# A change to a kernel

A Trainium2 kernel in raw Bass. Each change is traced through the code before it is run; then its result is given, and at the end why.

## The inputs

From the reference program:

~~~python
D_MODEL = 1024
BATCH = 1
SEQ = 256
DEPTH = 2
GRID_W = 64
CTX_LEN = 256
NORM_EPS = 1e-6
RW_HEAD_DIM = 64
RW_DIM = D_MODEL // 2
RW_HEADS = RW_DIM // RW_HEAD_DIM
RW_LORA_W = 32
RW_LORA_A = 32
RW_LORA_G = 96
RW_GN_EPS = 64e-5
RW_COLS = 3 * RW_DIM + 2 * RW_LORA_W + 2 * RW_LORA_A + RW_LORA_G
RW_SPLITS = (RW_DIM, 2 * RW_DIM, 3 * RW_DIM, 3 * RW_DIM + 2 * RW_LORA_W, 3 * RW_DIM + 2 * RW_LORA_W + 2 * RW_LORA_A)
MB_HEAD_DIM = 64
MB_DIM = D_MODEL // 2
MB_HEADS = MB_DIM // MB_HEAD_DIM
MB_GROUPS = 2
MB_STATE = 128
MB_CONV = 5
MB_CHUNK = 128
MB_XBC = MB_DIM + 2 * MB_GROUPS * MB_STATE
MB_COLS = MB_DIM + MB_XBC + 2 * MB_HEADS
MB_SPLITS = (MB_DIM, MB_DIM + MB_XBC)
MIX_IN = RW_COLS + MB_COLS
MIX_OUT = RW_DIM + MB_DIM
NA_HEAD_DIM = 64
NA_HEADS = D_MODEL // NA_HEAD_DIM
NA_KH = 8
NA_KW = 16
NA_QB = 16
NA_KB = 32
D_FF = 2816
N_EXPERTS = 8
TOP_K = 2
CONV_WIDTH = 3
D_CONV = 512
N_DIFF_HEADS = 4
DIFF_QK_DIM = 64
DIFF_V_DIM = 128
N_FOURIER_GROUPS = 8
def setup_inputs(seed=0):
    out = dict(first_inputs(seed))
    for name, value in second_inputs(seed + 1).items():
        if name != "x":
            out[name + "_2"] = value
    return out
def setup_inputs(seed=0):
    import zlib
    import numpy as np
    out = dict(_drawn_inputs(seed))
    spreads = {}
    factors = {'rw_w_up': 5.039,
     'rw_k_k': 2.896,
     'rw_k_a': 2.956,
     'rw_gn_w': 5.097,
     'rw_gn_b': 19.76,
     'mb_conv_b': 4.258,
     'mb_d': 4.603,
     'mb_norm_w': 2.811,
     'na_rpb': 27.257,
     'moe_router_b': 17.977,
     'ctx_2': 3.707,
     'ada_b_2': 5.807,
     'lambda_qk_2': 8.0,
     'subln_g_2': 8.0}
    for name, (base, spread) in spreads.items():
        noise = np.random.default_rng([zlib.crc32(name.encode()), seed]).standard_normal(out[name].shape)
        drawn = base * np.exp(spread * noise) if base else spread * noise
        out[name] = jnp.asarray(drawn.astype(out[name].dtype))
    for name, factor in factors.items():
        out[name] = (out[name] * factor).astype(out[name].dtype)
    return out
~~~

## The kernel

This version passes the check below. Parts that the changes do not touch are left out, as marked.

~~~python
import math
from contextlib import ExitStack
import numpy as np
import concourse.bass as bass
from concourse import mybir
F32 = mybir.dt.float32
ALU = mybir.AluOpType
ACT = mybir.ActivationFunctionType
AX = mybir.AxisListType
P = 128
D = 1024
KT = D // P
TC = 256
TL = 256
T = TC + TL
NCH = T // P
# ... lines 17 to 19 left out
RW = 512
# ... lines 21 to 26 left out
FT = FF // P
# ... lines 28 to 41 left out
RING = 6
SLOT = FT * P
# ... lines 44 to 60 left out
ROWS = [("mb_dt_bias", 16), ("mb_a_log", 16), ("mb_d", 8), ("moe_router_b", 8), ("lambda_qk_2", 256)]
# ... lines 62 to 69 left out
CONSTS = [("ident", 128), ("mean", 128), ("head", 128), ("upper", 128), ("upper_in", 128),
          ("lower", 128), ("lower_in", 128), ("diag16", 128), ("off32", 128), ("off64", 128),
          ("off128", 128), ("decay_f", 258), ("decay_b", 258), ("cs128", 256), ("dft_c", 512),
          ("dft_s", 512), ("cos", 256), ("sin", 256), ("turn", 128), ("win", 64), ("out_win", 64),
          ("first", 64), ("ones", 128), ("count", 128), ("heads", 128), ("one", 64)]
CO, NCONST = offsets(CONSTS)
EARLY = CO["head"]
# ... lines 77 to 82 stand in the diff
def constants():
    i = np.arange(P)[:, None]
    t = np.arange(P)[None, :]
    c = {}
    c["ident"] = i == t
    c["mean"] = np.full((P, P), 1.0 / D)
    c["ones"] = np.ones((P, P))
# ... lines 90 to 109 left out
    half = 16
# ... lines 111 to 130 left out
def plan_slots(w):
    slots, first = [], {}
    def add(name, source, k0, kt, cols):
        first[name] = len(slots)
# ... lines 135 to 140 left out
    add("zg", win, 0, KT, by(ZG0, RW))
# ... lines 142 to 172 left out
    def did(self, engine, *names):
        self.count[engine] = self.count.get(engine, 0) + 1
        for name in names:
            assert (engine, name) not in self.values, (engine, name)
            self.values[engine, name] = self.count[engine]
        return 1
    def at(self, engine, name):
        return 1 if self.known is None else self.known[engine, name]
# ... lines 181 to 187 left out
def build(nc, w, out, counts, stop="end"):
    did, at, now = counts.did, counts.at, counts.now
    PE, AC, VE, GP = "tensor", "scalar", "vector", "gpsimd"
    PEM, ACM, VEM = "tensor, experts", "scalar, experts", "vector, experts"
    slots, first = plan_slots(w)
    with ExitStack() as ctx:
# ... lines 194 to 198 left out
        def cut(t, start, *dims):
            n = int(np.prod(dims))
            ap = t[:, start:start + n]
            if len(dims) == 2:
                ap = ap.rearrange("p (a b) -> p a b", a=dims[0])
            if len(dims) == 3:
                ap = ap.rearrange("p (a b c) -> p a b c", a=dims[0], b=dims[1])
            if len(dims) == 4:
                ap = ap.rearrange("p (a b c d) -> p a b c d", a=dims[0], b=dims[1], c=dims[2])
            return ap
        consts, cols, rows = sb("consts", NCONST), sb("cols", NCOL), sb("rows", NROW)
        h_t, a_t, mix_t = sb("h", KT * T), sb("a", KT * T), sb("mix", KT * T)
        hT, aT, mix = (cut(t, 0, KT, T) for t in (h_t, a_t, mix_t))
        ring_t = sb("ring", RING * SLOT)
# ... lines 213 to 216 left out
        small = sb("small", 800)
        arena = sb("arena", 15872)
        bank = [ctx.enter_context(nc.psum_tensor(f"bank{b}", [P, 512], F32))[:, :] for b in range(8)]
# ... lines 220 to 223 left out
        def row(name, n):
            return rows[:, ROW[name]:ROW[name] + n]
# ... lines 226 to 233 left out
        pe_done, act_done, vec_done = sem("pe_done"), sem("act_done"), sem("vec_done")
        pool_done = sem("pool_done")
        pe_moe, ac_moe, ve_moe = sem("pe_moe"), sem("ac_moe"), sem("ve_moe")
        chunk_full = [sem(f"chunk_full{i}") for i in range(CHUNKS)]
        m_full = [sem(f"m_full{i}") for i in range(MRING)]
        router_in = sem("router_in")
        router_w = cut(sb("router", 64), 0, KT, NE)
        block_info = ctx.enter_context(nc.sbuf_tensor("block_info", [1, 16], mybir.dt.int32))[:, :]
        ctx2_in, bias_in, up_in, again_in, stored = (
# ... lines 243 to 250 stand in the diff
        ADA_COLS = 2048
        ada_rows = ring_t[0:98, 16384:16896]
        ada_first = [ring_t[:, ADA_COLS * k:ADA_COLS * k + ADA_COLS] for k in range(KT)]
        ada_pair = cut(h_t, 0, 2, ADA_COLS)
        xpad = cut(arena, 0, 8, 2, TC + 4)
        xb = cut(arena, 4160, 8, T)
        xt = cut(arena, 8256, NCH, RW)
        bt = cut(arena, 10304, NCH, 256)
        zg = cut(arena, 11328, NCH, RW)
# ... lines 260 to 265 left out
        dt_raw, dtv, a_tok, cs, ecs, sp1 = (cut(small, 64 * i, NCH, 2, 8) for i in range(6))
        a_neg, etot, dcs = small[:, 384:400], small[:, 400:408], small[:, 408:416]
        ss_m, rs_m = cut(small, 416, NCH, 2), cut(small, 424, NCH, 2)
# ... lines 269 to 275 left out
        mu0, mu0g, mug, less_ka = small[:, 660:673], small[:, 673:674], small[:, 674:676], small[:, 676:680]
        kk_sq = [ring_t[:, o:o + T] for o in (2048, 7680, 10496, 13312)]
        kk_var = ring_t[:, 4864:4864 + T]
        sig = [cut(ring_t, 5632, NCH, RW), cut(ring_t, 14080, NCH, RW)]
        ic = [cut(ring_t, 8448, 4, T), cut(h_t, 0, 4, T)]
        kd = [cut(ring_t, 11264, 4, T), cut(ring_t, 0, 4, T)]
        yt = cut(ring_t, 2048, NCH, RW)
# ... lines 283 to 289 left out
        of.update({f"ring {i}": ring_t for i in range(1, 6)})
# ... lines 291 to 327 left out
        negmax, esum, rsum = (cut(small, 32 * i, 16, 2) for i in range(3))
# ... lines 329 to 337 left out
        m_slots = [ring_t[:, MCOLS * i:MCOLS * i + MCOLS] for i in range(12)]
# ... lines 339 to 341 left out
        lg, gates, ge, rank, chosen = (cut(small, 16 * i, 2, NE) for i in range(5))
        cmp_, cm2 = cut(small, 80, 2, NE, NE), cut(small, 208, 2, NE, NE)
        mx, sm = small[:, 336:338], small[:, 338:340]
        place = cut(small, 340, 2, NE)
        over, order = small[:, 356:372], small[:, 372:388]
        posb, gateb = cut(small, 388, 2, 14), cut(small, 416, 2, 14)
        which, w_pick, info = cut(small, 444, EXTRA, 16), cut(small, 524, EXTRA, 16), small[:, 604:620]
        place_past = cut(small, 620, 2, 2, NE)
# ... lines 350 to 358 left out
        neg2, sum2, rec2 = (cut(small, 300 + 16 * i, 8, 2) for i in range(3))
        ratio2, ss2, scale2 = (small[:, 348 + 8 * i:356 + 8 * i] for i in range(3))
        rt = cut(arena, 12296, 2, TL)
        pd = cut(arena, 12808, 2, T)
        lamv = small[:, 0:8]
        lprod = cut(small, 16, 4, 64)
# ... lines 365 to 370 left out
        CENTRED = {st: hT if st == 13 else aT for st in (5, 6, 7, 8, 9, 10, 11, 12, 13)}
        SQUARES = {st: aT if st in (0, 1, 2, 4) else mix for st in range(14)}
# ... lines 373 to 375 left out
        def _(sy):
# ... lines 377 to 390 left out
            def load(s):
# ... lines 392 to 394 left out
                else:
                    sy.wait_ge(pe_done, at(PE, ("slot", old)))
                sy.dma_start(slot(s), slots[s][2]).then_inc(w_full[s % RING], 16)
# ... lines 398 to 414 left out
            while s < len(slots):
# ... lines 416 to 454 left out
                if s == first["moe"]:
                    for old in range(s - RING, s):
                        sy.wait_ge(pe_done, at(PE, ("slot", old)))
# ... lines 458 to 498 left out
        def _(pe):
            mm = nc.tensor.matmul
            def full(s):
                pe.wait_ge(w_full[s % RING], filled(s))
                return slot(s)
# ... lines 504 to 517 left out
            def keep_busy(n):
                for _ in range(n):
                    mm(bank[7][:, 0:256], ident, const("cs128", 256), start=True, stop=True,
                       skip_group_check=True)
            def normed(st, k):
                pe.wait_ge(act_done, at(AC, ("norm", st, k, 1)))
            def product(name, s0, n_slots, rhs, sl, banks, before, of=None, then=None):
                n = sl.stop - sl.start
                j = 0
                for s in range(s0, s0 + n_slots):
                    ws = full(s)
                    for t in range(2):
# ... lines 530 to 532 left out
                        for k in range(KT):
                            if j == 0 and of is not None:
                                normed(of, k)
                            i = mm(bank[b][:, 0:n], ws[:, k, t * P:t * P + P], rhs[:, k, sl],
                                   start=(k == 0), stop=(k == KT - 1))
                        marks = [(name, j)] + ([("slot", s)] if t else [])
# ... lines 539 to 544 left out
            def ada_tiles(k, ws, first_k, last_k):
                for t in range(4):
                    i = mm(bank[7][32 * t:32 * t + 2, :], csil[:, 0, k, :], ws[:, 512 * t:512 * t + 512],
                           start=first_k, stop=last_k, skip_group_check=True)
                return i
            def ada_turned(r):
                pe.wait_ge(act_done, at(AC, ("ada rows", r)))
                pick = ident[0:98, :].rearrange("p (t c) -> p t c", c=32)[:, :, 0:2]
                for q in range(4):
                    i = mm(bank[6][:, 8 * q:8 * q + 8], ada_rows[:, q * P:q * P + P], pick,
                           start=True, stop=True, skip_group_check=True)
# ... lines 556 to 563 left out
                ins.then_inc(pe_done, did(PE, ("ada pair", u)))
            pe.wait_ge(consts_in, 16)
            squares_in(0, slice(0, T))
            pe.wait_ge(vec_done, at(VE, "ada bank"))
            pe.wait_ge(act_done, at(AC, ("cond", 3)))
            for k in range(KT):
                pe.wait_ge(ada_in[k], 16)
# ... lines 571 to 594 stand in the diff
                for m in range(sources):
                    i = nc.tensor.transpose(bank[b][:, m * P:m * P + P], src(m), ident)
                i.then_inc(pe_done, did(PE, name))
            def rkv_tile(n, ks=range(KT)):
                s, m = first["rkv"] + n // 2, 96 if RKV[n] == 13 else P
                ws = full(s)
                for k in ks:
                    i = mm(bank[RKV_BANK[n]][0:m, :], ws[:, k, n % 2 * P:n % 2 * P + m], aT[:, k, :],
                           start=(k == 0), stop=(k == KT - 1), skip_group_check=True)
                if k == KT - 1:
                    i.then_inc(pe_done, did(PE, ("rkv", n), *([("slot", s)] if n % 2 else [])))
            def turned_x(c):
# ... lines 607 to 614 stand in the diff
            pe.wait_ge(act_done, at(AC, ("xb", 5)))
            turned_b(0)
            turned_b(1)
            pe.wait_ge(act_done, at(AC, ("xb", 7)))
            for g in range(2):
                for c in range(NCH):
                    cs_ = slice(c * P, c * P + P)
                    i = mm(bank[g][:, c * P:c * P + P], xb[:, 4 + g, cs_], xb[:, 6 + g, cs_],
                           start=True, stop=True, skip_group_check=True)
# ... lines 624 to 634 left out
            for c in range(NCH):
                for d in range(2):
                    i = mm(bank[6][:, 16 * c + 8 * d:16 * c + 8 * d + 8],
                           const("upper_in" if d == 0 else "lower_in"), a_tok[:, c, d, :],
                           start=True, stop=True, skip_group_check=True)
            i.then_inc(pe_done, did(PE, "cs"))
            u = 0
            for d in range(2):
                for step in range(NCH):
# ... lines 644 to 650 left out
                    for h in range(8):
                        i = mm(bank[h // 4][:, (h % 4) * P:(h % 4) * P + P],
                               a_tok[:, c, d, h:h + 1].broadcast_to([P, P]),
                               const("upper_in" if d == 0 else "lower_in"),
                               start=True, stop=True, skip_group_check=True)
# ... lines 656 to 664 left out
                    if u == 6:
                        pe.wait_ge(vec_done, at(VE, ("mods", 1)))
                        pe.wait_ge(act_done, at(AC, ("kk sq", 3)))
                        for j in range(4):
                            i = mm(bank[6][32 * j:32 * j + 32, :], const("head")[:, 48:80], kk_sq[j],
                                   start=True, stop=True, skip_group_check=True)
# ... lines 671 to 673 left out
                    if step:
                        for g in range(2):
                            i = mm(bank[3][:, 256 * g:256 * g + 256], xb[:, 6 + g, cs_],
                                   st_m[:, 256 * g:256 * g + 256], start=True, stop=True,
                                   skip_group_check=True)
                        i.then_inc(pe_done, did(PE, ("y off", u)))
                    pe.wait_ge(vec_done, at(VE, ("mt", u)))
                    for h in range(8):
                        i = mm(bank[2][:, h * HD:h * HD + HD], mt[:, h, :],
                               xdt[:, c, h * HD:h * HD + HD], start=True, stop=True,
                               skip_group_check=True)
                    i.then_inc(pe_done, did(PE, ("y diag", u)))
                    pe.wait_ge(vec_done, at(VE, ("xd2", u)))
                    for g in range(2):
                        i = mm(bank[4][:, 256 * g:256 * g + 256], bt[:, c, g * P:g * P + P],
                               xd2[:, 256 * g:256 * g + 256], start=True, stop=True,
                               skip_group_check=True)
# ... lines 691 to 703 left out
            def upwards(n):
# ... lines 705 to 712 left out
                for d in range(2):
                    ws, as_ = slice(32 * d, 32 * d + 32), slice(64 + 32 * d, 96 + 32 * d)
                    mm(bank[d], llw[ws, ns], upw[ws, :], start=True, stop=True
# ... lines 716 to 764 left out
            def grams(u):
                pe.wait_ge(act_done, at(AC, ("bkt", u)))
                pe.wait_ge(vec_done, at(VE, ("ar r", u)))
                for jj in range(2):
                    for banks, src in (((6, 1), bh), ((0, 5), kh)):
                        for q in range(2):
                            hp = slice(64 * q, 64 * q + 64)
                            i = mm(bank[banks[q]][:, 256 * jj:256 * jj + 256], src[hp, jj, :],
                                   ar[u % 2][hp, jj, :], start=True, stop=True, skip_group_check=True)
                i.then_inc(pe_done, did(PE, ("grams", u)))
            def grams_a(u):
                pe.wait_ge(vec_done, at(VE, ("bb", u, 1)))
                for jj in range(2):
                    for q in range(2):
                        hp = slice(64 * q, 64 * q + 64)
                        i = mm(bank[(6, 1)[q]][:, P * jj:P * jj + P], ar[u % 2][hp, jj, 0:P],
                               bh[hp, jj, :], start=True, stop=True, skip_group_check=True)
                i.then_inc(pe_done, did(PE, ("A", u)))
            def two(b, o, lhs, rhs):
                for m in range(2):
                    i = mm(bank[b][:, o + P * m:o + P * m + P], lhs[:, m, :], rhs[:, m, :],
                           start=True, stop=True, skip_group_check=True)
# ... lines 787 to 814 left out
            for u, (d, c, pg) in enumerate(UNITS):
# ... lines 816 to 845 left out
                for jj in range(2):
                    mm(bank[0][:, P * jj:P * jj + P], ar[u % 2][:, jj, 0:P],
                       sin_[u % 2][:, jj, :], start=True, stop=False,
                       skip_group_check=True)
                    for q in range(2):
                        h = 4 * pg + 2 * jj + q
                        i = mm(bank[0][:, P * jj + HD * q:P * jj + HD * q + HD],
                               kb[u % 2][:, 2 * q + jj, 0:P],
                               vt[:, c, h * HD:h * HD + HD],
                               start=False, stop=True, skip_group_check=True)
# ... lines 856 to 868 left out
                for jj in range(2):
                    mm(bank[5][:, P * jj:P * jj + P], ar[u % 2][:, jj, P:2 * P],
                       sin_[u % 2][:, jj, :], start=(jj == 0), stop=False, skip_group_check=True)
                    for q in range(2):
                        h = 4 * pg + 2 * jj + q
                        mm(bank[5][:, P * jj + HD * q:P * jj + HD * q + HD],
                           kb[u % 2][:, 2 * q + jj, P:2 * P], vt[:, c, h * HD:h * HD + HD],
                           start=False, stop=False, skip_group_check=True)
# ... lines 877 to 879 left out
                for jj in range(2):
                    for q in range(2):
                        i = mm(bank[0][:, P * jj + HD * q:P * jj + HD * q + HD],
                               half_of(TD, 0, q, 1)[:, jj, :], xs[:, jj, HD * q:HD * q + HD],
                               start=True, stop=True, skip_group_check=True)
# ... lines 885 to 888 left out
                for jj in range(2):
                    j = 2 * pg + jj
                    mm(bank[6][:, P * jj:P * jj + P], bkt[u % 2][:, jj, :], us[:, jj, :],
                       start=True, stop=False, skip_group_check=True)
                    i = mm(bank[6][:, P * jj:P * jj + P], bkt[u % 2][:, 2 + jj, :],
                           vt[:, c, j * P:j * P + P], start=False, stop=True,
                           skip_group_check=True)
                i.then_inc(pe_done, did(PE, ("s", u)))
                for jj in range(2):
                    for q in range(2):
                        i = mm(bank[5][:, P * jj + HD * q:P * jj + HD * q + HD],
                               bb[u % 2][:, 2 * q + jj, P:2 * P], us[:, jj, HD * q:HD * q + HD],
                               start=False, stop=True, skip_group_check=True)
                i.then_inc(pe_done, did(PE, ("y", u)))
            def mix_part(j, ks):
                sl = first["mix_out"] + j // 2
                ws = full(sl)
                for k in ks:
# ... lines 907 to 909 left out
                    i = mm(bank[MIX_BANKS[j % 5]], ws[:, k, j % 2 * P:j % 2 * P + P], src,
                           start=(k == 4), stop=(k == 3), skip_group_check=True)
                if ks[-1] == 3:
                    i.then_inc(pe_done, did(PE, ("mix out", j), *([("slot", sl)] if j % 2 else [])))
# ... lines 914 to 928 left out
            def sum_up(g):
                for q in QUADS_OF[g]:
# ... lines 931 to 933 left out
                    for t in range(4):
                        n = 4 * q + t
                        pe.wait_ge(vec_done, at(VE, ("chunk", 2 * n + 1)))
                        i = mm(bank[ROWS_BANK][32 * t:32 * t + 32, :], const("one", 64)[:, 31 - m:63 - m],
                               sums[n % SUMS].rearrange("p s n -> p (s n)"), start=(m == 0), stop=(m == 5),
                               skip_group_check=True)
# ... lines 940 to 947 left out
            for j in range(FT):
                for i_, kind in enumerate(("ffn1", "ffn3")):
                    s = first[kind, j // 2]
                    ws = full(s)
# ... lines 952 to 954 left out
                    for k in range(KT):
                        if j == 0 and i_ == 0:
                            normed(1, k)
                        i = mm(bank[2 * t + i_], ws[:, k, t * P:t * P + P], aT[:, k, :],
                               start=(k == 0), stop=(k == KT - 1))
                    i.then_inc(pe_done, did(PE, (kind, "tile", j), *([("slot", s)] if t else [])))
# ... lines 961 to 965 left out
            for n in range(KT):
                s = first["ffn2"] + n
                ws = full(s)
                if n >= 4:
                    pe.wait_ge(vec_done, at(VE, ("ffn res", n - 4)))
                for k in range(FT):
                    i = mm(bank[2 + n % 4], ws[:, k, :], G[:, k, :], start=(k == 0), stop=(k == FT - 1))
                i.then_inc(pe_done, did(PE, ("ffn out", n), ("slot", s)))
# ... lines 974 to 982 left out
            product("q1", first["qkv"], 4, aT, LAT, [1, 2],
# ... lines 984 to 986 left out
            product("k1", first["qkv"] + 4, 4, aT, slice(0, T), [1, 2],
                    lambda j: pe.wait_ge(act_done, at(AC, ("k1", j))))
            n = 0
            for half in range(4):
                s = first["qkv"] + 8 + half
                ws = full(s)
                for c in range(NCH):
# ... lines 994 to 998 left out
                    i.then_inc(pe_done, did(PE, ("v1", n), *([("slot", s)] if c == 3 else [])))
# ... lines 1000 to 1063 left out
            ws = router_w
            for c in range(2):
                for k in range(KT):
                    if c == 0:
                        normed(3, k)
                    i = mm(bank[1][:, 8 * c:8 * c + 8], aT[:, k, TC + c * P:TC + c * P + P],
                           ws[:, k, :], start=(k == 0), stop=(k == KT - 1), skip_group_check=True)
            i.then_inc(pe_done, did(PE, "router"))
            for n in range(4):
                c, f0 = n // 2, 4 * (n % 2)
                for m in range(4):
                    i = nc.tensor.transpose(bank[2 + n][:, m * P:m * P + P],
                                            aT[:, f0 + m, TC + c * P:TC + c * P + P], ident)
                i.then_inc(pe_done, did(PE, ("atok", n)))
            pe.wait_ge(vec_done, at(VE, "chosen"))
            mm(bank[6][:, 0:8], const("upper"), chosen[:, 0, :], start=True, stop=True,
               skip_group_check=True)
            mm(bank[6][:, 8:16], const("upper"), chosen[:, 1, :], start=True, stop=False,
               skip_group_check=True)
            mm(bank[6][:, 8:16], const("ones"), chosen[:, 0, :], start=False, stop=True,
               skip_group_check=True)
            for c in range(2):
                i = mm(bank[6][:, 16:24], const("ones"), chosen[:, c, :], start=(c == 0),
                       stop=(c == 1), skip_group_check=True)
# ... lines 1088 to 1091 left out
            def gather():
                for g in range(GROUPS_OF):
                    for c in range(2):
                        for q in range(4):
                            i = mm(bank[4 * (g // 2)][32 * q:32 * q + 32, 256 * (g % 2):256 * (g % 2) + 256],
                                   pm[:, c, 32 * g:32 * g + 32], by_tile(atok[:, c, :], q),
                                   start=(c == 0), stop=(c == 1), skip_group_check=True)
                return i
            def outputs_back():
                for half in range(2):
                    for g in range(GROUPS_OF):
                        for q in range(4):
                            tq = slice(32 * q, 32 * q + 32)
                            i = mm(bank[q][:, 256 * half:256 * half + 256], yp[tq, g, P * half:P * half + P],
                                   pgt[tq, g, :], start=(g == 0), stop=(g == GROUPS_OF - 1),
                                   skip_group_check=True)
# ... lines 1108 to 1111 left out
            def expert_block(e, mark):
# ... lines 1113 to 1123 left out
                for p in range(2):
                    for k in range(KT):
                        ws = [landed(16 * p + 2 * k + i) for i in range(2)]
                        for g in range(GROUPS_OF):
# ... lines 1128 to 1134 left out
                            for i_ in range(2):
                                b = bank[UP_BANKS[p][2 * g + i_]]
                                for t in range(4):
                                    i = mm(b[32 * t:32 * t + 32, 0:PART], ac_[:, g, 32 * k:32 * k + 32],
                                           by_tile(ws[i_], t), start=(k == 0),
                                           stop=(k == KT - 1), skip_group_check=True)
# ... lines 1141 to 1144 left out
                for n, (p, c) in enumerate(DOWN):
                    ws = landed(32 + n)
                    for g in range(GROUPS_OF):
# ... lines 1148 to 1152 left out
                        for q in range(4):
                            i = mm(bank[Y_BANKS[g]][32 * q:32 * q + 32, 0:256],
                                   gT[:, p, g, 32 * c:32 * c + 32],
                                   ws[:, 256 * q:256 * q + 256], start=(n == 0),
                                   stop=(n == len(DOWN) - 1), skip_group_check=True)
# ... lines 1158 to 1187 left out
            def context_keys(j):
                ws = full(first["kv2"] + j // 2)
                o = 256 * (j % 2)
                for k in range(KT):
                    i = mm(bank[6 + j // 2][:, o:o + 256], ws[:, k, j % 2 * P:j % 2 * P + P], aT[:, k, CTX],
                           start=(k == 0), stop=(k == KT - 1), skip_group_check=True)
                if j % 2:
                    i.then_inc(pe_done, did(PE, ("k2 ctx", j // 2)))
            def context_values(c):
                for half in range(2):
                    ws = full(first["kv2"] + 2 + half)
                    for k in range(KT):
                        i = mm(bank[5 - c][:, 256 * half:256 * half + 256], aT[:, k, c * P:c * P + P],
                               ws[:, k, :], start=(k == 0), stop=(k == KT - 1), skip_group_check=True)
# ... lines 1202 to 1218 left out
            for j in range(4):
                s = first["kv2"] + j // 2
                ws = full(s)
                if j >= 2:
                    pe.wait_ge(act_done, at(AC, ("k2", j - 2)))
                for k in range(KT):
                    if j == 0:
                        normed(5, k)
                    i = mm(bank[2 + j % 2][:, 0:TL], ws[:, k, j % 2 * P:j % 2 * P + P], aT[:, k, LAT],
                           start=(k == 0), stop=(k == KT - 1))
                i.then_inc(pe_done, did(PE, ("k2", j), *([("slot", s)] if j % 2 else [])))
            for n in range(4):
                half, c = n // 2, 2 + n % 2
                s = first["kv2"] + 2 + half
                ws = full(s)
                pe.wait_ge(act_done, at(AC, ("v2 ctx", n) if n < 2 else ("v2", n - 2)))
                for k in range(KT):
                    i = mm(bank[5 - n % 2][:, 0:256], aT[:, k, c * P:c * P + P], ws[:, k, :],
                           start=(k == 0), stop=(k == KT - 1))
                i.then_inc(pe_done, did(PE, ("v2", n), *([("slot", s)] if c == 3 else [])))
                turn(n)
            pe.wait_ge(act_done, at(AC, ("k2", 3)))
            product("in2", first["in2"], 8, aT, LAT, [2, 3],
# ... lines 1242 to 1259 left out
            def values2(w_):
# ... lines 1261 to 1265 left out
                for m in range(NCH):
                    i = mm(bank[6 + w_ % 2][:, o:o + P], pt2[:, w_ % 2, m, :], v2[:, m, hd * P:hd * P + P],
                           start=(m == 0), stop=(m == NCH - 1), skip_group_check=True)
# ... lines 1269 to 1292 left out
            def mlp(i, st):
# ... lines 1294 to 1297 left out
                product(("mlp1", i), first["mlp1", i], 16, aT, LAT, [2, 3],
                        lambda j: pe.wait_ge(vec_done, at(VE, ("relu2", i, j))), of=st)
                pe.wait_ge(vec_done, at(VE, ("relu2", i, F2T - 1)))
                for n in range(KT):
                    if n >= 2:
                        pe.wait_ge(vec_done, at(VE, (("mlp", i), n - 2)))
                    for half in range(2):
                        s = first["mlp2", i, n, half]
                        ws = full(s)
                        for k in range(16):
                            j = mm(bank[4 + n % 2][:, 0:TL], ws[:, k, :], G2[:, 16 * half + k, :],
                                   start=(half + k == 0), stop=(half * k == 15))
                        j.then_inc(pe_done, did(PE, ("slot", s), *([(("mlp", i), n)] if half else [])))
# ... lines 1311 to 1321 left out
            for c in range(2):
                for g in range(0, KT, 2):
                    if n >= 2:
                        pe.wait_ge(act_done, at(AC, ("fab", n - 2)))
                    for m in range(2):
                        if c == 0:
                            normed(9, g + m)
                        i = mm(bank[2 + n % 2][:, 256 * m:256 * m + 256],
                               aT[:, g + m, TC + c * P:TC + c * P + P], const("cs128", 256),
                               start=True, stop=True, skip_group_check=True)
# ... lines 1332 to 1347 left out
        def _(ac):
# ... lines 1349 to 1372 left out
            def apply(st, sl):
                for k in range(KT):
                    ac.wait_ge(vec_done, at(VE, ("norm", st, k)))
                    for s in range(2):
                        if SEQS[s].start < sl.start or SEQS[s].stop > sl.stop:
                            continue
                        dst, bias = aT, 0.0
# ... lines 1380 to 1387 left out
                        src = hT if st == 13 else aT
# ... lines 1389 to 1392 left out
            def ada_rows_out(r):
                copy(("ada rows", r), ada_rows, bank[7][0:98, :])
            ac.wait_ge(cols_in, 16)
            for i, name in enumerate(("c_ctx", "c", "c_ctx_2", "c_2")):
                act(csil[:, i // 2, :, i % 2], col(name, 0, 8), ACT.Silu
                    ).then_inc(act_done, did(AC, ("cond", i)))
            ac.wait_ge(h_in, 2 * 16)
# ... lines 1400 to 1408 stand in the diff
                copy(("xbc", j), xpad[:, j, :, 2:TC + 2],
                     bank[j % 2].rearrange("p (s t) -> p s t", s=2))
            for j in range(2):
                xbc_copy(j)
            ac.wait_ge(vec_done, at(VE, "dt_raw"))
            flat = small[:, 320:384]
            act(flat, small[:, 0:64], ACT.Abs).then_inc(act_done, did(AC, "abs"))
# ... lines 1416 to 1419 left out
            act(a_neg, row("mb_a_log", 16), ACT.Exp).then_inc(act_done, did(AC, "a_neg"))
            for j in range(2, 8):
                xbc_copy(j)
            for j in range(8):
                ac.wait_ge(vec_done, at(VE, ("conv", j)))
                act(xb[:, j, :], xb[:, j, :], ACT.Silu).then_inc(act_done, did(AC, ("xb", j)))
# ... lines 1426 to 1438 left out
            act(small[:, 256:320], small[:, 192:256], ACT.Exp).then_inc(act_done, did(AC, "ecs"))
            for u in range(8):
# ... lines 1441 to 1443 left out
                act(small[:, 400:416], small[:, 400:416], ACT.Exp
# ... lines 1445 to 1461 left out
            act(small[:, 424:432], small[:, 416:424], ACT.Sqrt).then_inc(act_done, did(AC, "rs_m"))
# ... lines 1463 to 1532 left out
            act(small[:, 96:128], small[:, 64:96], ACT.Sqrt).then_inc(act_done, did(AC, "yr root"))
# ... lines 1534 to 1559 left out
            for j in range(FT):
# ... lines 1561 to 1563 left out
                act(sg[j % 2], bank[2 * (j % 2)], ACT.Silu).then_inc(act_done, did(AC, ("sg", j)))
# ... lines 1565 to 1606 left out
            act(small[:, 32:48], small[:, 32:48], ACT.Exp).then_inc(act_done, did(AC, "ge"))
# ... lines 1608 to 1615 left out
            act(small[:, 700:701], ident[:, 0:1], ACT.Copy).then_inc(ac_moe, per)
            ac.wait_ge(vec_done, at(VE, "blocks"))
            blocks = ac.value_load(block_info[0:1, 13:14], min_val=NE, max_val=NE + EXTRA)
            with ac.Fori(0, blocks) as e:
                def of_pe(name):
                    ac.wait_ge(pe_moe, e * pper + at(PEM, name))
                for p in range(2):
                    for g in range(GROUPS_OF):
# ... lines 1624 to 1627 left out
                        act(sgm[n % 2], bank[UP_BANKS[p][2 * g]][:, 0:PART], ACT.Silu
# ... lines 1629 to 1728 left out
        def _(ve):
            V = nc.vector
            def wide(ap, *shape):
                return ap.broadcast_to([P, *shape])
# ... lines 1733 to 1744 left out
            def scaled(st, sl):
# ... lines 1746 to 1750 left out
                dst = hT if st == 13 else aT
# ... lines 1752 to 1772 left out
            def ada_out(r):
                ve.wait_ge(pe_done, at(PE, ("ada turned", r)))
                V.tensor_tensor(mods[:, 16 * r:16 * r + 16, :].rearrange("p (t q) c -> p q t c", q=4),
                                cut(bank[6], 0, 4, 4, 2),
                                wide(col("b_ada", 16 * r, 16).rearrange("p (t q) -> p q t", q=4)[:, :, :, None],
                                     4, 4, 2), ALU.add).then_inc(vec_done, did(VE, ("mods", r)))
            def scales(stages):
                ve.wait_ge(vec_done, now(VE))
                for st in stages:
# ... lines 1782 to 1787 left out
                    else:
                        w_ = col("norm_ffn" if piece else "norm_mix", 8 * layer, 8)
                        V.scalar_tensor_tensor(gs[:, g, :, :], mods[:, at0:at0 + 8, :], 1.0,
                                               wide(w_[:, :, None], 8, 2), ALU.add, ALU.mult
# ... lines 1792 to 1834 left out
            def shift(n):
# ... lines 1836 to 1838 left out
                    rows_, dst, prev, next_ = slice(0, 96), llg[0:96, :], mug[0:96, 0:1], mug[0:96, 1:2]
                else:
                    rows_, prev, next_ = slice(0, P), col("mu_prev", j), col("mu_next", j)
                    dst = llw if j == 12 else (r_, k_, v_)[j // 4][:, j % 4, :]
                dst = dst.rearrange("p (s t) -> p s t", s=2)
                z = bank[RKV_BANK[n]][rows_, :].rearrange("p (s t) -> p s t", s=2)
                op(("shift 1", n), V.scalar_tensor_tensor(dst[:, :, 1:TC], z[:, :, 0:TC - 1], prev,
# ... lines 1846 to 1855 stand in the diff
                    op("dtv", V.scalar_tensor_tensor(small[:, 64:128], small[:, 0:64], 0.0, small[:, 320:384],
                                                     ALU.max, ALU.add))
                    op("a_tok", V.scalar_tensor_tensor(
                        a_tok.rearrange("p c d h -> p c (d h)"), dtv.rearrange("p c d h -> p c (d h)"), -1.0,
                        wide(a_neg[:, None, :], NCH, 16), ALU.mult, ALU.mult))
                ve.wait_ge(act_done, at(AC, ("xbc", j)))
                dst = xb[:, j, :].rearrange("p (s t) -> p s t", s=2)
# ... lines 1863 to 1878 left out
            for d in range(2):
                for g in range(2):
                    mask = const("upper_in" if d == 0 else "lower_in")
                    V.tensor_tensor(gram[:, d, g, :, :], cut(bank[g], 0, NCH, P),
                                    wide(mask[:, None, :], NCH, P), ALU.mult
# ... lines 1884 to 1888 left out
            for d in range(2):
                for c in range(NCH):
                    V.tensor_tensor(cut(xdt[:, c, :], 0, 8, HD), cut(xt[:, c, :], 0, 8, HD),
                                    wide(dtv[:, c, d, :][:, :, None], 8, HD), ALU.mult
                                    ).then_inc(vec_done, did(VE, ("xdt", d, c)))
                if d == 0:
                    ve.wait_ge(pe_done, at(PE, "cs"))
                    V.tensor_copy(small[:, 192:256], bank[6][:, 0:64]).then_inc(vec_done, did(VE, "cs"))
                    shift(0)
                for step in range(NCH):
# ... lines 1899 to 1916 left out
                    for g in range(2):
                        V.tensor_tensor(mt[:, 4 * g:4 * g + 4, :], mt[:, 4 * g:4 * g + 4, :],
                                        wide(gram[:, d, g, c, :][:, None, :], 4, P), ALU.mult
                                        ).then_inc(vec_done, did(VE, ("mt", u) if g else ("mt 0", u)))
                    ve.wait_ge(act_done, at(AC, ("exp tot", u)))
                    V.tensor_tensor(cut(xd2, 0, 8, HD), cut(xdt[:, c, :], 0, 8, HD),
                                    wide(dcs[:, :, None], 8, HD), ALU.mult
# ... lines 1924 to 1933 left out
                    if step:
                        if step == 1 and d == 0:
                            ve.wait_ge(act_done, at(AC, "ecs"))
                        op(("off", u), V.tensor_tensor(
                            cut(dec_t, 0, 8, HD), cut(bank[3], 0, 8, HD),
                            wide(ecs[:, c, d, :][:, :, None], 8, HD), ALU.mult))
                        op(("y2", u), V.tensor_tensor(ym[:, c, :], ym[:, c, :], dec_t[:, 0:512], ALU.add))
                        op(("st", u), V.tensor_tensor(cut(st_m, 0, 8, HD), cut(st_m, 0, 8, HD),
                                                      wide(etot[:, :, None], 8, HD), ALU.mult))
# ... lines 1943 to 1953 left out
            for c in range(NCH):
                op(("dx", c), V.tensor_tensor(cut(tmp[:, c, :], 0, 8, HD), cut(xt[:, c, :], 0, 8, HD),
                                              wide(row("mb_d", 8)[:, :, None], 8, HD), ALU.mult))
            op("ym 1", V.tensor_tensor(ym, ym, tmp, ALU.add))
            op("ym 2", V.tensor_tensor(ym, ym, zg, ALU.mult))
# ... lines 1959 to 1964 left out
            op("ym ss", V.tensor_reduce(small[:, 416:424], cut(mix_t, 0, 8, 256), AX.X, ALU.add))
            op("ss_m", V.tensor_scalar(small[:, 416:424], small[:, 416:424], 1.0 / 256, RMS_EPS,
# ... lines 1967 to 1989 left out
            op("rs_m", V.reciprocal(small[:, 416:424], small[:, 424:432]))
            flat = ym.rearrange("p c (g n) -> p (c g) n", g=2)
            V.tensor_tensor(flat, flat, wide(small[:, 416:424][:, :, None], 8, 256), ALU.mult
# ... lines 1993 to 2032 left out
            def masked(u, q):
                m_t = const("lower" if UNITS[u][0] else "upper", 256)
                ve.wait_ge(pe_done, at(PE, ("grams", u)))
                for name, b, dst in (("bb", (6, 1)[q], bb), ("kb", (0, 5)[q], kb)):
                    V.tensor_tensor(dst[u % 2][:, 2 * q:2 * q + 2, :], cut(bank[b], 0, 2, 256),
                                    wide(m_t[:, None, :], 2, 256), ALU.mult
                                    ).then_inc(vec_done, did(VE, (name, u, q)))
            def masked_a(u, q):
                m_a = const("upper" if UNITS[u][0] else "lower")
                ve.wait_ge(pe_done, at(PE, ("A", u)))
                V.tensor_tensor(dm[u % 2][:, 2 * q:2 * q + 2, :], cut(bank[(6, 1)[q]], 0, 2, P),
                                wide(m_a[:, None, :], 2, P), ALU.mult
                                ).then_inc(vec_done, did(VE, ("dm", u, q)))
            diag = wide(const("diag16")[:, None, None, :], 2, 2, P)
            eye = wide(ident[:, None, None, :], 2, 2, P)
# ... lines 2048 to 2080 left out
            def bridge_mask(u, lv):
                off = wide(const(("off32", "off64", "off128")[lv])[:, None, :], 4, P)
# ... lines 2083 to 2155 left out
            m_, v_h, rt_ = small[:, 32:64], small[:, 64:96], small[:, 96:128]
            op("yr sum", V.tensor_reduce(m_, yh, AX.X, ALU.add))
            op("yr mean", V.tensor_scalar(m_, m_, 1.0 / HD, None, ALU.mult))
            op("yr centre", V.tensor_tensor(yh, yh, wide(m_[:, :, None], 32, HD), ALU.subtract))
# ... lines 2160 to 2164 left out
            op("yr norm", V.tensor_tensor(yh, yh, wide(m_[:, :, None], 32, HD), ALU.mult))
# ... lines 2166 to 2197 left out
            op("rb 0", V.tensor_tensor(flat, flat, wide(const("win", 64)[:, None, :], 96, 64), ALU.mult))
            op("rb", V.tensor_tensor(flat, flat, wide(const("out_win", 64)[:, None, :], 96, 64), ALU.add))
# ... lines 2200 to 2211 left out
            def output(u):
                j, qt = NA_UNITS[u]
                ve.wait_ge(pe_done, at(PE, ("o1", u)))
                V.tensor_tensor(cut(otok[:, qt, :], j * P, 2, HD), cut(bank[6], 128 * (u % 2), 2, HD),
                                wide(rsum[:, u, :][:, :, None], 2, HD), ALU.mult
# ... lines 2217 to 2289 left out
            V.memset(small[:, 701:702], 0.0).then_inc(ve_moe, per)
            for i in range(2):
                op(("order part", i), V.tensor_tensor(cmp_[:, i], cut(const("first", 64), 0, NE, NE),
                                                      wide(over[:, None, NE * i:NE * i + NE], NE, NE), ALU.mult))
# ... lines 2294 to 2512 left out
~~~

## The check

Each version is built for the chip and then run in the instruction-level simulator with its race detector on. The run must end, and the outputs must be finite and agree with the reference within bounds. A version can fail by a data race, a semaphore race, a deadlock, NaN or inf, wrong values, a read of memory that it has not written, or a refusal by the build. The simulator fills memory that was never written with NaN and refuses most reads of bytes that still belong to an earlier tile. The race detector takes semaphore waits and drains, with what follows from them, as order. Queue order serves between TensorE's matmuls and transposes, except in the row-tile case below; on another engine it does not order a compute instruction's write after an earlier compute instruction's read, whatever the distance. It also counts as data races, when nothing orders them, two engines on one PSUM bank and 32-partition quadrant, reads included; two matmuls from different row tiles of one tiling mode into one bank and quadrant; and two Pool instructions in which different Q7 cores both read or both write the same 16 partitions, the cores being counted from each operand's start partition. A wait on an engine's compute instruction covers its earlier compute instructions. Most reads of SBUF or PSUM bytes last written under another tensor's name are refused, padding included.

## Change 1, to the kernel above

~~~diff
--- before.py
+++ after.py
@@ -77,6 +77,7 @@
 BIG = -1e30
 RKV_SLOTS = [(0, 256), (RW, 256), (RW + 256, 256), (3 * RW, 224), (256, 256), (2 * RW, 256), (2 * RW + 256, 256)]
 RKV = [0, 1, 4, 5, 6, 7, 12, 13, 2, 3, 8, 9, 10, 11]
+DT_BANKS = (0, 1, 6, 7)
 RKV_BANK = [7] + [5] * 9 + [4, 6, 7, 5]
 MIX_BANKS = (1, 2, 3, 4, 7)
 LATE_BANKS = ((4, 6, 7, 0), (1, 2, 3, 5))
@@ -243,8 +244,13 @@
             sem(n) for n in ("ctx2_in", "bias_in", "up_in", "again_in", "stored"))
         UNITS = [(d, step if d == 0 else step ^ 1, pg)
                  for d in range(2) for step in range(NCH) for pg in range(2)]
+        gate_and_dt = cut(ring_t, SLOT, KT, 272)
         def slot(s):
             kt, width, _ = slots[s]
+            if s == first["zg"] + 1:
+                return gate_and_dt[:, :, 0:256]
+            if s == first["dt"]:
+                return gate_and_dt[:, :, 256:272]
             return cut(ring_t, (s % RING) * SLOT, kt, width)
         def filled(s):
             return 16 * (s // RING + 1)
@@ -571,24 +577,24 @@
                 i = ada_tiles(k, ada_first[k], k == 0, k == KT - 1)
                 i.then_inc(pe_done, did(PE, ("ada", k)))
             ada_turned(0)
-            for half in range(2):
-                s = first["zg"] + half
-                ws = full(s)
-                for c in range(NCH):
-                    for k in range(KT):
-                        if half == 0 and c == 0:
-                            normed(0, k)
-                        i = mm(bank[2 + c][:, half * 256:half * 256 + 256], aT[:, k, c * P:c * P + P],
-                               ws[:, k, :], start=(k == 0), stop=(k == KT - 1),
-                               skip_group_check=True)
-                i.then_inc(pe_done, did(PE, ("zg", half), ("slot", s)))
-            s = first["dt"]
-            ws = full(s)
+            ws = full(first["zg"])
             for c in range(NCH):
                 for k in range(KT):
-                    i = mm(bank[6][:, 16 * c:16 * c + 16], aT[:, k, c * P:c * P + P], ws[:, k, :],
-                           start=(k == 0), stop=(k == KT - 1), skip_group_check=True)
-            i.then_inc(pe_done, did(PE, "dt", ("slot", s)))
+                    if c == 0:
+                        normed(0, k)
+                    i = mm(bank[2 + c][:, 0:256], aT[:, k, c * P:c * P + P], ws[:, k, :],
+                           start=(k == 0), stop=(k == KT - 1))
+            i.then_inc(pe_done, did(PE, ("zg", 0), ("slot", first["zg"])))
+            full(first["zg"] + 1)
+            full(first["dt"])
+            for c in range(NCH):
+                for k in range(KT):
+                    i = mm(bank[DT_BANKS[c]][:, 0:272], aT[:, k, c * P:c * P + P], gate_and_dt[:, k, :],
+                           start=(k == 0), stop=(k == KT - 1))
+                i.then_inc(pe_done, did(PE, ("zg dt", c), *([("slot", first["zg"] + 1), ("slot", first["dt"])]
+                                                           if c == NCH - 1 else [])))
+            for c in range(2):
+                pe.wait_ge(act_done, at(AC, ("zg", 1, c)))
             product("xbc", first["xbc"], 4, aT, slice(0, T), [0, 1],
                     lambda j: pe.wait_ge(act_done, at(AC, ("xbc", j))))
             def turned(name, src, b, sources=4):
@@ -607,8 +613,8 @@
                 turned(("xt", c), lambda m: xb[:, m, c * P:c * P + P], 2 + c % 2)
             def turned_b(c):
                 turned(("bt", c), lambda m: xb[:, 4 + m, c * P:c * P + P], 4 + c % 2, 2)
+            pe.wait_ge(act_done, at(AC, ("zg", 1, 3)))
             rkv_tile(0, range(0, 4))
-            pe.wait_ge(act_done, at(AC, ("zg", 3)))
             pe.wait_ge(act_done, at(AC, ("xb", 3)))
             turned_x(0)
             turned_x(1)
@@ -1400,9 +1406,14 @@
             for k in range(KT):
                 square(0, slice(0, T), k)
             norm(0, slice(0, T))
-            ac.wait_ge(pe_done, at(PE, ("zg", 1)))
+            ac.wait_ge(pe_done, at(PE, ("zg", 0)))
             for c in range(NCH):
-                act(zg[:, c, :], bank[2 + c], ACT.Silu).then_inc(act_done, did(AC, ("zg", c)))
+                act(zg[:, c, 0:256], bank[2 + c][:, 0:256], ACT.Silu).then_inc(act_done, did(AC, ("zg", 0, c)))
+            for c in range(NCH):
+                ac.wait_ge(pe_done, at(PE, ("zg dt", c)))
+                ac.wait_ge(vec_done, at(VE, "dt_raw" if c == NCH - 1 else ("dt_raw", c)))
+                act(zg[:, c, 256:512], bank[DT_BANKS[c]][:, 0:256], ACT.Silu
+                    ).then_inc(act_done, did(AC, ("zg", 1, c)))
             ac.wait_ge(vec_done, at(VE, "xpad edges"))
             def xbc_copy(j):
                 ac.wait_ge(pe_done, at(PE, ("xbc", j)))
@@ -1846,10 +1857,11 @@
                                                           dst[:, :, 1:TC], ALU.mult, ALU.add))
                 op(("shift", n), V.scalar_tensor_tensor(dst[:, :, 0:TC - 1], z[:, :, 1:TC], next_,
                                                         dst[:, :, 0:TC - 1], ALU.mult, ALU.add))
-            ve.wait_ge(pe_done, at(PE, "dt"))
-            V.tensor_tensor(dt_raw.rearrange("p c d h -> p c (d h)"), cut(bank[6], 0, NCH, 16),
-                            wide(row("mb_dt_bias", 16)[:, None, :], NCH, 16), ALU.add
-                            ).then_inc(vec_done, did(VE, "dt_raw"))
+            for c in range(NCH):
+                ve.wait_ge(pe_done, at(PE, ("zg dt", c)))
+                V.tensor_tensor(small[:, 16 * c:16 * c + 16], bank[DT_BANKS[c]][:, 256:272],
+                                row("mb_dt_bias", 16), ALU.add
+                                ).then_inc(vec_done, did(VE, "dt_raw" if c == NCH - 1 else ("dt_raw", c)))
             for j in range(8):
                 if j == 5:
                     ve.wait_ge(act_done, at(AC, "a_neg"))
~~~

### Trace

1. Hunks in order.
   - Constants: DT_BANKS = (0, 1, 6, 7).
   - Slot map: slot zg+1 and slot dt become the column ranges 0:256 and 256:272 of `gate_and_dt`, at ring columns from SLOT.
   - TensorE: zg half 0 goes to banks 2 to 5, columns 0:256; zg half 1 and dt are fused at N=272 into banks 0, 1, 6, 7; marks ("zg", 0) and, new, ("zg dt", c); two waits stand before xbc.
   - TensorE: the wait on zg moves in front of `rkv_tile(0, ...)` and names ("zg", 1, 3).
   - ScalarE: eight half-width Silu copies, marks ("zg", 0, c) and ("zg", 1, c), with waits on VectorE.
   - VectorE: four [P,16] dt additions replace one, marks ("dt_raw", c) and "dt_raw".

2. Ring geometry. `SLOT = FT * P` = 22*128 = 2816. `gate_and_dt` has 8*272 = 2176 columns, so it covers 2816..4992, inside ring entry 1 (2816..5632). The fixed offset SLOT suits zg+1 being slot 1, with zg at 0 and dt at 2; the `add` calls show zg as the first printed one. The two destinations interleave per k: row k has 1024 bytes of gate, then 64 bytes of dt. They are disjoint, so two unordered DMAs do not overlap. Each DMA keeps partitions in dim 0, and the innermost step is one.

3. Could the dt load land in its new place while the ada weights are still read there? `ada_first[k]` spans 2048k..2048k+2048, so 4992 lies in piece 2 (4096..6144). The old slot 1 ended at 4864, also in piece 2, and old slot 2 began at 5632 in piece 2. Either position therefore needs the ("ada", 2) point. The wait lines for early loads are left out, but the pieces they must cover for slots 1 and 2 do not grow. pe_done is monotone.

4. Refill of the ring. Slot 7 reuses entry 1 and waits for ("slot", 1); slot 8 reuses entry 2 and waits for ("slot", 2). Both marks sit on the c = 3 matmul of the fused loop. That matmul is the last reader of both ranges, and the skill's TensorE page has matmuls completing in program order. `full(first["zg"] + 1)` waits w_full[1] >= 16 and `full(first["dt"])` waits w_full[2] >= 16 before the fused loop. Slot 7's DMA write over dt's bytes is thus ordered after dt's own DMA, through TensorE. No second increment of either semaphore can precede its first wait. The marks are unique, so the assertion in `did` holds. kk_var starts at 4864 and overlaps the last 128 columns, but it belongs to the much later kk stage, behind later pe_done values.

5. Matmul legality. N=256 and N=272 fp32 take 1024 and 1088 bytes, within one 2 KiB bank. Each bank holds one group with start at k=0 and stop at k=7, so no second start clears a partial sum. Both the old halves sharing a bank and the shared dt bank are gone. K is 128 everywhere, giving one row tile.

6. Are banks 0 and 1 free when c = 0 and 1 write them? Formerly the first xbc matmuls took them, behind `full` and `normed(0, k)` for all k. In the new code, zg half 0 at c = 0 runs `normed(0, 0)` to `normed(0, 7)` before the fused loop. The old code had no other cross-engine wait between there and xbc. The same protection holds at the earlier position.

7. Is bank 6 free at c = 2? `ada_turned(0)` wrote it and `ada_out` reads it on VectorE to form the mods. The normalisation consumes those mods, and `normed` waits for it. Old dt relied on this same chain for bank 6 and it remains in front.

8. Is bank 7 free at c = 3? `ada_tiles` wrote it, then ScalarE's `copy(("ada rows", r), ada_rows, bank[7][0:98, :])` read it. `ada_turned` starts with `pe.wait_ge(act_done, at(AC, ("ada rows", r)))`, so the read ended before. `keep_busy` also writes bank 7. No call stands in the contiguous printed code from the ada loop to the xbc product; the inside of `product` is partly left out.

9. ScalarE and VectorE readers on one bank. For c = 0: TensorE completes ("zg dt", 0), VectorE reads bank 0 columns 256:272 and marks ("dt_raw", 0), and ScalarE waits for that mark before reading 0:256. For c = 2 the same happens in bank 6. For c = 3 VectorE's mark is "dt_raw", and ScalarE selects that same name. While ScalarE reads bank 0, VectorE may read bank 1 and TensorE may write bank 6: different banks, so no collision.

10. Next writers. The xbc product writes banks 0 and 1 after ("zg", 1, 0) and ("zg", 1, 1), each of which also implies VectorE's read. Bank 7 is next taken by `rkv_tile(0, range(0, 4))`, since RKV_BANK[0] = 7; the wait on ("zg", 1, 3) now stands just in front of it. Bank 6's next printed writer is cs, later still. Banks 2 and 3 are taken by `turned_x`, banks 4 and 5 by `turned_b`, all behind the same wait, which covers ("zg", 0, 0..3) as earlier ScalarE instructions.

11. Does a cycle arise? ScalarE waits ("zg", 0), then for each c the fused matmul and the dt addition, then copies xbc. TensorE needs ("zg", 1, 0) and ("zg", 1, 1) before xbc; these need only fused chunks already issued. VectorE's additions need only ("zg dt", c). xbc tiles from j = 2 wait for copies that ScalarE issues after all eight Silu copies, none of which needs xbc. The wait before rkv needs nothing from rkv. Every edge points backwards.

12. Values. zg[:, c, 0:256] comes from bank 2+c and zg[:, c, 256:512] from DT_BANKS[c], filling all 512 columns. dt_raw has 16 values per chunk at small[:, 16c:16c+16], matching `cut(small, 0, NCH, 2, 8)`, and 256:272 holds the 16 dt columns. The bias row is [P,16], so no broadcast is needed. The Abs over small[:, 0:64] waits for "dt_raw", the last of the four, which covers the earlier ones. VectorE has one PSUM input per addition, which is legal, and fp32 reads at column 256 are aligned.

13. Renamed marks: "dt", PE ("zg", 1) and AC ("zg", 3) vanish from the printed code, and every printed use is updated. zg's distant reader "ym 2" runs long after ScalarE marks later than the Silu copies.

14. Weighing: the riskiest access is ScalarE's read of bank 7 against `rkv_tile(0)`, closed by `pe.wait_ge(act_done, at(AC, ("zg", 1, 3)))`. The shared bank reads are closed by the dt_raw waits. The residual risk lies in left-out code. The forecast is a pass.

Verdict before the run: it passes the check (chance of passing: 88 in 100).

### Result

The version passed the check. It also gave the right result on a Trainium2 chip.

## Why change 1 passed

A near version failed with a data race:

~~~text
PsumBankConflict: PSUM bank conflict (core 0): Activation READ(bank0) and the earlier DVE READ(bank0) both use PSUM bank 0, partitions 0-31, and nothing orders them: the earlier instruction is DVE instruction #21 and engine Activation is only synchronized with DVE instructions through #15.
Prior Instruction I-16822 : DVE TensorTensor wait:S[pe_done]>=12 out=[dt.float32@small_set:[[800, 128], [1, 16]]] in=[dt.float32@bank0_set+256:[[512, 128], [1, 16]], dt.float32@rows_set:[[304, 128], [1, 16]]] op=AluOpType.add  update:S[vec_done]++1
[cut]
~~~

From that version to this one:

~~~diff
--- before.py
+++ after.py
@@ -596,5 +596,4 @@
             for c in range(2):
                 pe.wait_ge(act_done, at(AC, ("zg", 1, c)))
-            pe.wait_ge(vec_done, at(VE, ("dt_raw", 1)))
             product("xbc", first["xbc"], 4, aT, slice(0, T), [0, 1],
                     lambda j: pe.wait_ge(act_done, at(AC, ("xbc", j))))
@@ -616,5 +615,4 @@
                 turned(("bt", c), lambda m: xb[:, 4 + m, c * P:c * P + P], 4 + c % 2, 2)
             pe.wait_ge(act_done, at(AC, ("zg", 1, 3)))
-            pe.wait_ge(vec_done, at(VE, "dt_raw"))
             rkv_tile(0, range(0, 4))
             pe.wait_ge(act_done, at(AC, ("xb", 3)))
@@ -1414,4 +1412,5 @@
             for c in range(NCH):
                 ac.wait_ge(pe_done, at(PE, ("zg dt", c)))
+                ac.wait_ge(vec_done, at(VE, "dt_raw" if c == NCH - 1 else ("dt_raw", c)))
                 act(zg[:, c, 256:512], bank[DT_BANKS[c]][:, 0:256], ACT.Silu
                     ).then_inc(act_done, did(AC, ("zg", 1, c)))
~~~

The easiest place to break is the new sharing of a bank. `bank[DT_BANKS[c]]` holds gate sums in columns 0:256 and dt sums in 256:272, and one mark, ("zg dt", c), releases both readers. VectorE adds the bias to the dt columns while ScalarE takes Silu of the gate columns. The columns are disjoint, but bank and quadrant are the same. The rule counts two engines on one PSUM bank and quadrant as a conflict, reads included; it is in the check's text, in the Trainium skill's page "PSUM — Partial Sum Buffer", and in the message.

The line that keeps it right is `ac.wait_ge(vec_done, at(VE, "dt_raw" if c == NCH - 1 else ("dt_raw", c)))`. The near version lacked it. Its message names the VectorE addition reading `bank0_set+256`, 16 columns wide, into `small_set`, then an Activation read of bank 0, with Activation synchronized only through VectorE #15 while the addition is #21. The near version's waits on ("dt_raw", 1) and "dt_raw" sat on TensorE: they protected its next writes to the banks but ordered nothing between the two readers. With the ScalarE wait, ("zg", 1, c) also implies VectorE's read, so both TensorE waits could go.

The trace in hindsight. The forecast was right. Step 9 decided it: it orders the VectorE read before the ScalarE read in each shared bank. Step 10 adds that the marks TensorE waits for imply VectorE's read too, which is why the near version's TensorE waits are not needed. Steps 2 and 4 took zg as slot 0 with dt at 2, step 3 left the early-load waits unseen, and step 8 could not see all of `product`; the passing check settles these for the simulator. The separate chip run gave the right result.

To carry over. When a change puts results for two engines in one PSUM bank and releases both with one matmul mark, check for a wait between the two readers themselves; disjoint columns and waits before the next matmul do not order them.
